# A change to a kernel

A Trainium2 kernel in raw Bass. Each change is traced through the code before it is run; then its result is given, and at the end why.

## The inputs

From the reference program:

~~~python
D_MODEL = 1024
BATCH = 1
SEQ = 512
DEPTH = 1
MLSTM_HEADS = 4
MLSTM_HEAD_DIM = D_MODEL // MLSTM_HEADS
MLSTM_WIDTH = MLSTM_HEADS * MLSTM_HEAD_DIM
MLSTM_CONV = 4
MLSTM_CHUNK = 128
ATTN_GROUPS = ((128, 1), (512, 4), (2048, 16))
ATTN_HEADS_PER_GROUP = 8
ATTN_HEAD_DIM = 64
ATTN_N_GROUPS = len(ATTN_GROUPS)
ATTN_HEADS = ATTN_N_GROUPS * ATTN_HEADS_PER_GROUP
ATTN_WIDTH = ATTN_HEADS * ATTN_HEAD_DIM
ATTN_OUT = ATTN_HEADS_PER_GROUP * ATTN_HEAD_DIM
ATTN_BLOCK = 128
N_BUCKETS = 32
MAX_DISTANCE = 2048
D_FF = -(-8 * D_MODEL // (3 * 256)) * 256
EPS = 1e-6
IN_SIZES = (MLSTM_WIDTH, MLSTM_WIDTH, MLSTM_WIDTH, 2 * MLSTM_HEADS, MLSTM_WIDTH,
            ATTN_WIDTH, ATTN_WIDTH, ATTN_WIDTH, 2 * D_MODEL)
IN_WIDTH = sum(IN_SIZES)
GLA_HEADS = 4
GLA_DK = 128
GLA_DV = 256
GLA_GATE_RANK = 16
GLA_TAU = 16.0
GLA_CHUNK = 64
NSA_HEADS = 8
NSA_GROUPS = 2
NSA_REP = NSA_HEADS // NSA_GROUPS
NSA_DH = 64
NSA_CMP_LEN = 32
NSA_CMP_STRIDE = 16
NSA_SLC_LEN = 64
def setup_inputs(seed=0):
    out = dict(first_inputs(seed))
    for name, value in second_inputs(seed + 1).items():
        if name != "x":
            out[name + "_2"] = value
    return out
def setup_inputs(seed=0):
    import zlib
    import numpy as np
    out = dict(_drawn_inputs(seed))
    spreads = {}
    factors = {'conv_b': 5.586, 'mlstm_norm_g': 4.632, 'nsa_cmp_pe_k_2': 29.98, 'norm_ffn_g': 3.435}
    for name, (base, spread) in spreads.items():
        noise = np.random.default_rng([zlib.crc32(name.encode()), seed]).standard_normal(out[name].shape)
        drawn = base * np.exp(spread * noise) if base else spread * noise
        out[name] = jnp.asarray(drawn.astype(out[name].dtype))
    for name, factor in factors.items():
        out[name] = (out[name] * factor).astype(out[name].dtype)
    return out
~~~

## The kernel

This version passes the check below. Parts that the changes do not touch are left out, as marked.

~~~python
import numpy as np
import concourse.bass as bass
from concourse import mybir
from contextlib import ExitStack
D = 1024
S = 512
DFF = 2816
NR = 3
NW = 3
FFN_PARTS = [(0, 8), (8, 16), (16, 22)]
EPS = 1e-6
NEG = -1e30
COLS = {}
_at = 0
for _name, _n in [("mix_g", 8), ("conv_w", 64), ("conv_b", 16), ("mnorm", 8), ("ffn_g", 8), ("final_g", 8),
                  ("pre2", 8), ("post2", 8), ("fpre2", 8), ("fpost2", 8), ("balpha", 4), ("glag", 2),
                  ("bif", 2), ("eps", 1), ("one", 1), ("nhalf", 4), ("pek", 32), ("pev", 32)]:
    COLS[_name] = _at
    _at += _n
NCOL = _at
CON = {}
_at = 0
# ... lines 23 to 26 left out
NCON = _at
def unit_order():
    u = []
    def add(name, j, k0=0, k=8):
        u.append((name, j, k0, k))
    def ffn(sfx):
        for a, b in FFN_PARTS:
            for t in range(a, b):
                add("gate" + sfx, t)
                add("up" + sfx, t)
            for j in range(8):
                add("down" + sfx, j, a, b - a)
    def head(h):
        for n in ("qm", "km", "vm"):
            for j in (0, 1):
                add(n, 2 * h + j)
    def pair(hp):
        for g in range(3):
            for n in ("qa", "ka", "va"):
                add(n, 4 * g + hp)
# ... lines 47 to 90 left out
_MARKS = []
BUSY_DVE = ("qm", "km", "vm", "om", "qa", "ka", "va", "gb", "nq", "kc", "vc", "ks", "vs",
            "kw", "vw", "mg", "pg", "mn")
class Queue:
    def __init__(self, sem):
        self.sem, self.n, self.items, self.seen = sem, 0, [], {}
    def wait(self, *tokens):
        for t in tokens:
            if t is None:
                continue
            if isinstance(t, list):
                self.wait(*t)
                continue
            sem, v = t
            if self.seen.get(id(sem), 0) < v:
                self.seen[id(sem)] = v
                self.items.append((None, sem, v))
    def op(self, fn, *tokens):
        self.wait(*tokens)
        self.n += 1
        self.items.append((fn, self.sem, 1))
        return (self.sem, self.n)
    def quiet(self, fn, *tokens):
        self.wait(*tokens)
        self.items.append((fn, None, 0))
    def dma(self, fn, chan, *tokens):
        self.wait(*tokens)
        chan[1] += 16
        self.items.append((fn, chan[0], 16))
        return (chan[0], chan[1])
    def last(self):
        return (self.sem, self.n) if self.n else None
    def replay(self, eng):
        for fn, sem, v in self.items:
            if fn is None:
                eng.wait_ge(sem, v)
            elif sem == 'mark':
                _MARKS.append((fn, prev.ins.name))
            elif sem is None:
                prev = fn()
            else:
                prev = fn()
                prev.then_inc(sem, v)
def build(nc, xT_d, wst_d, con_d, col_d, relb_d, oh_d, wa2_d, w2_d, out_d, scr_d):
# ... lines 135 to 137 left out
    ALU = mybir.AluOpType
    ACT = mybir.ActivationFunctionType
    AX = mybir.AxisListType.X
    ctx = ExitStack()
    with ctx:
        def sb(name, shape, dt=f32):
            return ctx.enter_context(nc.sbuf_tensor(name, shape, dt))
        def sem(name):
            return ctx.enter_context(nc.semaphore(name))
        ARN = 20288
        XT = sb("XT", [128, 8, 512])
        HH = sb("HH", [128, 8, 512], r32)
        HL = sb("HL", [128, 8, 512], r32)
        AH = sb("AH", [128, 8, 512], r32)
        AL = sb("AL", [128, 8, 512], r32)
        RAW = sb("RAW", [128, NR, 1024])
        WH = sb("WH", [128, NW, 1024], r32)
        WL = sb("WL", [128, NW, 1024], r32)
        C = sb("C", [128, NCON])
        COL = sb("COL", [128, NCOL])
        AR = sb("AR", [128, ARN])
        PS = ctx.enter_context(nc.psum_tensor("PS", [128, 8, 512], f32))
        PE = Queue(sem("s_pe"))
        AC = Queue(sem("s_act"))
        DV = Queue(sem("s_dve"))
        GP = Queue(sem("s_pool"))
        SP = Queue(sem("s_sp"))
# ... lines 165 to 173 left out
        V, A, T, G = nc.vector, nc.scalar, nc.tensor, nc.gpsimd
        RB = sb("RB", [128, 512])[:, :]
        VT = sb("VT", [128, 512])
        GT = sb("GT", [128, 96])
        RC = sb("RC", [128, 16])
        HX, AX_ = (HH, HL), (AH, AL)
        def f(ap):
            return ap.bitcast(f32)
        def col(name, j=0, p0=0, p1=128, n=1):
            return COL[p0:p1, COLS[name] + j:COLS[name] + j + n]
        def con(name, a=0, b=None, p0=0, p1=128):
            n = {"ident": 128, "big": 128, "mean": 128, "sel": 512, "ba": 512, "bc": 124, "m01": 124, "glam": 64}[name]
            return C[p0:p1, CON[name] + a:CON[name] + (n if b is None else b)]
        class Arena:
            def __init__(self, at):
                self.at = at
            def __call__(self, n):
                o = self.at
                self.at += n
                assert self.at <= ARN, self.at
                return AR[:, o:o + n]
        def ident(n=128):
            return con("ident", 0, n, 0, n)
        def act(out, in_, func, *tok, **kw):
            return AC.op(lambda: A.activation(out, in_, func, **kw), *tok)
        def acopy(out, in_, *tok, scale=1.0):
            return AC.op(lambda: A.activation(out, in_, ACT.Copy, scale=scale), *tok)
        def tt(out, a, b, op, *tok):
            return DV.op(lambda: V.tensor_tensor(out, a, b, op), *tok)
        def ts(out, a, s1, s2, op0, op1, *tok):
            return DV.op(lambda: V.tensor_scalar(out, a, s1, s2, op0, op1), *tok)
        def stt(out, a, s, b, op0, op1, *tok):
            return DV.op(lambda: V.scalar_tensor_tensor(out=out, in0=a, scalar=s, in1=b, op0=op0, op1=op1), *tok)
        def ptt(out, a, b, op, *tok):
            return GP.op(lambda: G.tensor_tensor(out, a, b, op), *tok)
        def vcopy(out, in_, *tok):
            return DV.op(lambda: V.tensor_copy(out, in_), *tok)
        def mm(out, l, r, start, stop, *tok, inc=False):
            fn = lambda: T.matmul(out, l, r, start=start, stop=stop)
            return PE.op(fn, *tok) if inc else PE.quiet(fn, *tok)
        def tp(out, in_, idn, *tok, inc=False):
            fn = lambda: T.transpose(out, in_, idn)
            return PE.op(fn, *tok) if inc else PE.quiet(fn, *tok)
        free = [None] * 8
        class Ring:
            def __init__(self, banks):
                self.banks, self.i = banks, 0
            def take(self):
                b = self.banks[self.i % len(self.banks)]
                self.i += 1
                return b, free[b]
        PR = Ring([0, 1])
        TR = Ring([5, 6])
        SB = [2, 3, 4]
        OB = 7
# ... lines 229 to 231 left out
        def raw_unit(i):
            return order[i][0] in ("w1k", "w1v")
        def load_more(most=1000):
            while len(loaded) < len(order) and most > 0:
                most -= 1
                i = len(loaded)
                if i < NR:
                    waits = []
                elif raw_unit(i - NR):
                    if i - NR not in used:
                        return
                    waits = [used[i - NR]]
                elif i - NR < len(split_done):
                    waits = split_done[i - NR]
                else:
                    return
                k = order[i][3]
                loaded.append(SP.dma(lambda i=i, k=k: nc.sync.dma_start(RAW[:, i % NR, 0:k * 128],
                                                                        wst_d[i, :, 0:k * 128]),
                                     s_raw[i % NR], *waits))
        def split_next():
            i = len(split_done)
            if i >= len(order):
                return
            if raw_unit(i):
                split_done.append([loaded[i]])
                return
            k = order[i][3]
            raw, hi, lo = RAW[:, i % NR, 0:k * 128], WH[:, i % NW, 0:k * 128], WL[:, i % NW, 0:k * 128]
            gone = used.get(i - NW)
            th = acopy(hi, raw, loaded[i], gone)
            low = ptt if i % 2 and order[i][0] in BUSY_DVE else tt
            tl = low(lo, raw, f(hi), ALU.subtract, loaded[i], th, gone)
            split_done.append([th, tl])
            load_more()
        def open_unit(key):
            i = started[0]
            started[0] += 1
            assert order[i] == key, (order[i], key)
            while len(split_done) < min(i + NW, len(order)) and len(split_done) - NW < len(used):
                split_next()
            return i
        class Filler:
            def __init__(self, gens, points):
                self.gens, self.total, self.points = list(gens), 4 * len(gens), points
                self.acc = self.done = 0
            def step(self):
                while self.gens:
                    try:
                        next(self.gens[0])
                        return
                    except StopIteration:
                        self.gens.pop(0)
            def __call__(self, w=1):
                self.acc += w * self.total / self.points
                while self.done < int(self.acc + 1e-6):
                    self.step()
                    self.done += 1
            def drain(self):
                while self.gens:
                    self.step()
                flush(True)
        last_unit = [None]
        pending = []
        hooks = []
        def flush(all_=False):
            n = len(pending)
            for _ in range(n):
                pending.pop(0)()
            if all_ and pending:
                flush(True)
        def together(*gens):
            gens = list(gens)
            while gens:
                for g in list(gens):
                    try:
                        next(g)
                    except StopIteration:
                        gens.remove(g)
        def run(gen):
            try:
                while True:
                    next(gen)
            except StopIteration as e:
                return e.value
        def proj(*a):
            return run(gproj(*a))
        def gproj(name, j, X, xtok, k0=0, nk=8):
            i = open_unit((name, j, k0, nk))
            b, fr = PR.take()
            XH, XL = X
            PE.wait(fr, split_done[i])
            t = None
            for k in range(nk):
                if k == nk - 2 and len(hooks) == 2:
                    hooks.pop(0)()
                wh, wl = WH[:, i % NW, k * 128:(k + 1) * 128], WL[:, i % NW, k * 128:(k + 1) * 128]
                mm(PS[:, b, :], wh, XH[:, k, :], k == 0, False, xtok[k])
                mm(PS[:, b, :], wh, XL[:, k, :], False, False)
                t = mm(PS[:, b, :], wl, XH[:, k, :], False, k == nk - 1, inc=(k == nk - 1))
                if k % 2 and k < nk - 1:
                    if k == nk // 2 - 1:
                        flush()
                    yield
            used[i] = t
            last_unit[0] = t
            flush()
            if hooks:
                yield
            while hooks:
                hooks.pop(0)()
            flush()
            return b, t
        def split_from(bank_or_sb, XH, XL, j, *tok):
            th = acopy(XH[:, j, :], bank_or_sb, *tok)
            tl = tt(XL[:, j, :], bank_or_sb, f(XH[:, j, :]), ALU.subtract, th, *tok)
            return [th, tl]
        s_col = AC.dma(lambda: nc.scalar.dma_start(COL[:, :], col_d), d_col)
        s_c = AC.dma(lambda: nc.scalar.dma_start(C[:, :], con_d), d_con)
        xtok = []
        for j, n in ((0, 1), (1, 1), (2, 2), (4, 2), (6, 2)):
            t = SP.dma(lambda j=j, n=n: nc.sync.dma_start(XT[:, j:j + n, :], xT_d[:, j:j + n, :]), d_x[len(xtok)])
            xtok += [t] * n
            if j < 4:
                load_more(1)
        def mark(name):
            PE.items.append((name, 'mark', 0))
        def fence():
            F = [PE.last(), AC.last(), DV.last(), GP.last()]
            GP.wait(*F)
            AC.wait(*F)
            DV.wait(*F)
            return F
        class Stats:
            def __init__(self, sq, acc):
                self.sq, self.acc, self.n, self.last, self.t, self.rest = sq, acc, 0, [None, None], None, None
            def add(self, src, *tok, scale=1.0):
                q = self.n % 2
                dst = self.acc if self.n == 0 else self.sq[q]
                t1 = act(dst, src, ACT.Square, *tok, self.last[q], scale=scale)
                if self.n == 7:
                    self.rest = (dst, t1)
                else:
                    self.t = t1 if self.n == 0 else ptt(self.acc, self.acc, dst, ALU.add, t1, self.t)
                    self.last[q] = None if self.n == 0 else self.t
                self.n += 1
                return t1
            def fold(self):
                b, fr = TR.take()
                for q in range(4):
                    mm(PS[:, b, q:q + 1], self.acc[:, q * 128:(q + 1) * 128], con("mean", 0, 1), True, False,
                       self.t, fr, s_c)
                    t = mm(PS[:, b, q:q + 1], self.rest[0][:, q * 128:(q + 1) * 128], con("mean", 0, 1), False, True,
                           self.rest[1], inc=(q == 3))
                return b, t
        RBT = [None]
        def broadcast(dst, c, *tok, gone=None):
            b, fr = TR.take()
            for q in range(4):
                x = c[:, q:q + 1]
                x = bass.AP(x.tensor, x.offset, [list(x.ap[0]), [0, 128]])
                t = mm(PS[:, b, q * 128:(q + 1) * 128], x, ident(), True, True, *tok, fr, s_c, inc=(q == 3))
            free[b] = acopy(dst, PS[:, b, :], t, gone)
            return free[b]
        def inverse_root(c, src, *tok):
            t = ts(c, src, EPS, None, ALU.add, ALU.bypass, *tok)
            return t, ptt(c, c, col("nhalf", 0, n=4), ALU.pow, t)
        def norm_hooks(stats, *gone):
            tr = [None]
            def one():
                b, tm = stats.fold()
                free[b], tr[0] = inverse_root(RC[:, 0:4], PS[:, b, 0:4], tm, PE.last())
            def two():
                RBT[0] = broadcast(RB, RC[:, 0:4], tr[0], gone=[DV.last(), GP.last()])
            return [one, two]
        def rms(stats, dst=None, *tok):
            b, tm = stats.fold()
            free[b], t = inverse_root(RC[:, 0:4], PS[:, b, 0:4], tm, PE.last())
            te = broadcast(RB if dst is None else dst, RC[:, 0:4], t, gone=list(tok))
            if dst is None:
                RBT[0] = te
            return te
        def power(dst, src, scale, *tok, n=1):
            t = GP.op(lambda: G.tensor_scalar(dst, src, scale, EPS, ALU.mult, ALU.add), *tok)
            return ptt(dst, dst, col("nhalf", 0, n=n), ALU.pow, t)
        def scaled(dst, b, t, *tok, p0=0, p1=128, scale=None):
            if scale is None:
                return tt(dst, PS[p0:p1, b, :], RB[p0:p1, :], ALU.mult, t, RBT[0], *tok)
            return stt(dst, PS[p0:p1, b, :], scale, RB[p0:p1, :], ALU.mult, ALU.mult, t, RBT[0], *tok)
        def operand(j, src, g, X, *tok):
            th = act(X[0][:, j, :], src, ACT.Copy, *tok, scale=g)
            tl = stt(X[1][:, j, :], src, g, f(X[0][:, j, :]), ALU.mult, ALU.subtract, th, *tok)
            return [th, tl]
        st0 = Stats([AR[:, 0:512], AR[:, 512:1024]], AR[:, 1024:1536])
        GG = COL[:, COLS["pre2"]:COLS["pre2"] + 8]
# ... lines 427 to 437 left out
        DV.wait(s_c)
        hooks.extend(norm_hooks(st0))
        SLOT = [AR[:, 4608 * i:4608 * (i + 1)] for i in range(2)]
        ar = Arena(4608)
# ... lines 442 to 451 left out
        WT = ar(1280)
# ... lines 453 to 459 left out
        conv_free = [None, None]
        def conv(name, h, j):
            b, t = yield from gproj(name, 2 * h + j, HX, htok)
            c = (0 if name == "qm" else 8) + 2 * h + j
            dst = (hq if name == "qm" else hk)[h % 2][:, j * 512:(j + 1) * 512]
            t1 = scaled(xc[:, 4:516], b, t, conv_free[0])
            free[b] = t1
            t2 = DV.op(lambda: V.memset(xc[:, 0:4], 0.0), conv_free[0])
            t3 = ts(yc, xc[:, 1:513], col("conv_w", 4 * c), col("conv_b", c), ALU.mult, ALU.add, t1, t2, conv_free[1])
            for q in range(1, 4):
                t3 = stt(yc, xc[:, 1 + q:513 + q], col("conv_w", 4 * c + q), yc, ALU.mult, ALU.add, t3)
            conv_free[0] = t3
            t4 = act(th_, yc, ACT.Tanh, t3, conv_free[1], scale=0.5)
            def end():
                mq[(h, name, j)] = conv_free[1] = stt(dst, th_, 1.0, yc, ALU.add, ALU.mult, t4, last_att.get(h - 2))
            pending.append(end)
            yield
        vt_free = [None]
        def to_tokens(src, dst3, tsrc, *tok):
            b, fr = TR.take()
            for t_ in range(4):
                x = tp(PS[:, b, t_ * 128:(t_ + 1) * 128], src[:, t_ * 128:(t_ + 1) * 128], ident(), tsrc, fr,
                       inc=(t_ == 3))
            free[b] = vcopy(dst3, PS[:, b, :].rearrange("p (t e) -> p t e", t=4), x, *tok)
            return x, free[b]
        def vproj(h, j):
            b, t = yield from gproj("vm", 2 * h + j, HX, htok)
            t1 = scaled(yf, b, t, vt_free[0])
            free[b] = t1
            def end():
                x, y = to_tokens(yf, hv[h % 2].rearrange("p (t e) -> p t e", t=4)[:, :, j * 128:(j + 1) * 128], t1,
                                 last_att.get(h - 2))
                vt_free[0] = x
                mq[(h, "vm", j)] = y
            pending.append(end)
            yield
        def sig_tile(done, dst, b, t, *tok):
            t0 = scaled(dst, b, t, *tok)
            free[b] = t0
            t1 = act(dst, dst, ACT.Tanh, t0, scale=0.5)
            pending.append(lambda: done(ts(dst, dst, 0.5, 0.5, ALU.mult, ALU.add, t1)))
        so_free = [None, None]
        def oproj(h, j):
            b, t = yield from gproj("om", 2 * h + j, HX, htok)
            sig_tile(lambda x: mq.update({(h, "om", j): x}), so[:, j * 512:(j + 1) * 512], b, t, so_free[j])
            yield
        def head_units(h):
            return ([conv("qm", h, j) for j in (0, 1)] + [conv("km", h, j) for j in (0, 1)] +
                    [vproj(h, j) for j in (0, 1)])
        pair_tok = {}
        pair_last = {}
        pv_free = [None]
        ptmp = xc[:, 0:512]
        def pair_units(hp, tmp, tmpfree):
            sl = SLOT[hp % 2]
            def one(g, kind):
                b, t = yield from gproj(("qa", "ka", "va")[kind], 4 * g + hp, HX, htok)
                o = (3 * g + kind) * 512
                gone = pair_last.get(hp - 2)
                if kind < 2:
                    tk = scaled(sl[:, o:o + 512], b, t, gone, scale=0.125 if kind == 0 else None)
                    free[b] = tk
                else:
                    t1 = scaled(tmp, b, t, tmpfree[0])
                    free[b] = t1
                    def end():
                        x, tk = to_tokens(tmp, sl[:, o:o + 512].rearrange("p (t e) -> p t e", t=4), t1, gone)
                        tmpfree[0] = x
                        pair_tok[hp].append(tk)
                    pending.append(end)
                if kind < 2:
                    pair_tok.setdefault(hp, []).append(tk)
                yield
            return [one(g, k) for g in range(3) for k in range(3)]
        hu = head_units(0)
        PR.banks = [0, 1, 2, 3]
        if_ = []
        def if_unit():
            if_.extend((yield from gproj("if", 0, HX, htok)))
        together(hu[0], hu[1], if_unit())
        r = [x[0:4, :] for x in g4]
        gtk = {}
        def gates(b, t):
            t1 = scaled(r[0], b, t, p0=0, p1=4)
            t2 = scaled(r[1], b, t, p0=32, p1=36)
            free[b] = t2
            t1 = ts(r[0], r[0], col("bif", 0, 0, 4), None, ALU.add, ALU.bypass, t1)
            t2 = ts(r[1], r[1], col("bif", 1, 0, 4), None, ALU.add, ALU.bypass, t2)
            t3 = stt(r[2], r[1], -1.0, r[1], ALU.mult, ALU.max, t2)
            t4 = act(r[2], r[2], ACT.Exp, t3, scale=-1.0)
            t5 = act(r[2], r[2], ACT.Ln, t4, bias=col("one", 0, 0, 4))
            t7 = DV.op(lambda: V.memset(r[3], 1.0))
            yield
            yield
            yield
            t6 = stt(r[1], r[1], 0.0, r[2], ALU.min, ALU.subtract, t5, t2)
            t8 = DV.op(lambda: V.tensor_tensor_scan(r[2], r[3], r[1], 0.0, ALU.mult, ALU.add), t6, t7)
            gtk["a"] = tt(r[0], r[0], r[2], ALU.subtract, t8)
            gtk["M"] = DV.op(lambda: V.tensor_tensor_scan(r[1], r[3], r[0], 0.0, ALU.mult, ALU.max), gtk["a"])
            t11 = tt(r[2], r[2], r[1], ALU.add, gtk["M"])
            gtk["e"] = act(r[2], r[2], ACT.Exp, t11, scale=-1.0)
        tone = [DV.op(lambda i=i: V.memset(hv[i][:, :].rearrange("p (t e) -> p t e", t=4)[:, :, 256:257], 1.0))
                for i in range(2)][-1]
        together(gates(*if_), hu[2])
        for u in hu[3:]:
            run(u)
        flush(True)
        t9, tM, t12 = gtk["a"], gtk["M"], gtk["e"]
        b, fr = TR.take()
        for s in range(4):
            tp(PS[:, b, 4 * s:4 * s + 4], r[0][:, s * 128:(s + 1) * 128], ident(4), t9, fr)
            tc = tp(PS[:, b, 16 + 4 * s:20 + 4 * s], r[2][:, s * 128:(s + 1) * 128], ident(4), t12, inc=(s == 3))
        tcol = vcopy(acol, PS[:, b, 0:16], tc)
        tcol = vcopy(ecol, PS[:, b, 16:32], tc)
        free[b] = tcol
        ar = Arena(0)
        SP.wait(GP.last(), AC.last(), DV.last())
        DV.wait(GP.last())
        tab, oh, vecs = ar(24), ar(1920), ar(1920)
        t0 = SP.dma(lambda: nc.sync.dma_start(tab[0:32, :], relb_d), d_vec)
        t0 = SP.dma(lambda: nc.sync.dma_start(oh[0:33, :], oh_d), d_vec)
        t1 = DV.op(lambda: V.memset(tab[32:33, :], NEG))
        tv = []
        for g in range(3):
            for a, n in ((0, 512), (512, 128)):
                b, fr = TR.take()
                tm = mm(PS[0:24, b, 0:n], tab[0:33, :], oh[0:33, g * 640 + a:g * 640 + a + n], True, True,
                        t0, t1, fr, inc=True)
                free[b] = acopy(vecs[0:24, g * 640 + a:g * 640 + a + n], PS[0:24, b, 0:n], tm)
                tv = free[b]
        tvec = SP.dma(lambda: nc.sync.dma_start(scr_d.rearrange("g h i -> h g i"),
                                                vecs[0:24, :].rearrange("p (g i) -> p g i", g=3)), d_vec, tv)
        AC.wait(tvec)
        DV.wait(tvec)
        ya_tok = [None] * 8
        mark("gates+h0")
        PR.banks = [0, 1]
        mb_free = [None]
        e_free = [None, None]
        wt_free = [None]
        hm_free = [None]
        yf_free = [None]
        ya = VT[:, :]
        for h in range(4):
            units = [oproj(h, j) for j in (0, 1)]
            units += head_units(h + 1) if h < 3 else pair_units(0, ptmp, conv_free)
            filler = Filler(units, 16)
            q, k, v = hq[h % 2], hk[h % 2], hv[h % 2]
            b, fr = TR.take()
            t = mm(PS[:, b, :], con("sel", 128 * h, 128 * h + 128, 0, 4), r[1], True, True, tM, fr, inc=True)
            tmb = acopy(Mb, PS[:, b, :], t, mb_free[0])
            free[b] = tmb
            filler()
            tw = []
            wo = [0, 512, 896, 1152]
            for s in range(4):
                n = 512 - 128 * s
                b = SB[s % 3]
                for c in (0, 1):
# ... lines 619 to 621 left out
                E = Et[s % 2]
# ... lines 623 to 643 left out
            def normed(i, tp_):
                hmv = hm[:, i * 256:(i + 1) * 256]
                return ts(hmv, hmv, stat[:, 32 + 2 * i:33 + 2 * i], rs[:, i:i + 1], ALU.subtract, ALU.mult, tp_)
# ... lines 647 to 692 left out
        F = fence()
# ... lines 694 to 697 left out
        MG = ar(4096)
        MG3 = MG.rearrange("p (j t) -> p j t", j=8)
        BI = [ar(1280), ar(1280)]
        SS = [ar(1280), ar(1280)]
        PT = ar(1280)
# ... lines 703 to 706 left out
        def load_bias(h):
            t = BI[h % 2]
            SP.wait(bias_free[h - 2])
            for g in (1, 2):
                src = bass.AP(scr_d.tensor, scr_d.offset + (g * 24 + g * 8 + h) * 640, [[1, 128], [1, 512]])
                SP.dma(lambda g=g, src=src: nc.sync.dma_start(t[:, (g - 1) * 512:g * 512], src), d_bias[h % 2])
            src0 = bass.AP(scr_d.tensor, scr_d.offset + h * 640, [[1, 128], [1, 256]])
            bias_tok[h] = SP.dma(lambda: nc.sync.dma_start(t[:, 1024:1280], src0), d_bias[h % 2])
        load_bias(0)
        load_bias(1)
        def rev(ap, start, n, outer=None):
            dims = [list(ap.ap[0])] + ([list(outer)] if outer else []) + [[-1, n]]
            return bass.AP(ap.tensor, ap.offset + start, dims)
# ... lines 720 to 738 left out
        def att_a(it):
# ... lines 740 to 743 left out
            W = 128 * (n + 1)
# ... lines 745 to 753 left out
        def att_s(it, toks):
# ... lines 755 to 757 left out
            W = 128 * (n + 1)
# ... lines 759 to 771 left out
            N = 2 * W + W0
            t3 = DV.op(lambda: V.tensor_reduce(nm, Sx[:, 0:N], AX, ALU.max, negate=True), t1, t2, sc_free[par])
            t4 = AC.op(lambda: A.activation(Sx[:, 0:N], Sx[:, 0:N], ACT.Exp, bias=nm, accum_out=l), t3)
            return t4, (par, N, l)
        def transposes(Sx, nblk, tS, filler, first):
            out = []
            m = 0
            while m < nblk:
                if m == 8:
                    filler()
                c = min(4, nblk - m)
                b, fr = TR.take()
                for q in range(c):
                    t = tp(PS[:, b, q * 128:(q + 1) * 128], Sx[:, (m + q) * 128:(m + q + 1) * 128], ident(), tS, fr,
                           inc=(q == c - 1))
                e = acopy if (m // 4 + first) % 2 else vcopy
                free[b] = e(PT[:, m * 128:(m + c) * 128], PS[:, b, 0:c * 128], t, pt_free[0])
                out.append(free[b])
                m += c
            return t, out
        LAST_N = 1
        ORD_N = (3, 0, 2, 1)
# ... lines 794 to 820 left out
            for m, it in enumerate(items):
                fill()
                cur = nxt
                sm = att_a(items[m + 1]) if m + 1 < len(items) else None
                fill()
                t, t2, nxt = att_b(it, *cur, fill, sm)
            pair_last[hp] = t
            fill.drain()
            b, fr = TR.take()
            for n in range(4):
                t = tp(PS[:, b, n * 128:(n + 1) * 128], yb[:, n * 128:(n + 1) * 128], ident(), t2, fr, inc=(n == 3))
            yb_free[0] = t
            yb_tok[hp] = split_from(PS[:, b, :], AH, AL, hp, t, pa_done)
            free[b] = yb_tok[hp]
        pa_done = last_unit[0]
        vt = AR[:, ar.at:ar.at]
        vtmp_free = [None]
        vtmp = yf2 = None
        for hp in range(3):
            run_pair(hp, pair_units(hp + 1, VT[:, :], vtmp_free))
        gb3 = SLOT[0][:, 0:4096].rearrange("p (j t) -> p j t", j=8)
        gtok = [None] * 8
        def gbu(j):
            b, t = yield from gproj("gb", j, HX, htok)
            sig_tile(lambda x: gtok.__setitem__(j, x), gb3[:, j, :], b, t, pair_last[2])
            yield
        run_pair(3, [gbu(j) for j in range(8)])
        mark("attn1")
        PR.banks = [0, 1, 2, 3]
        mt = []
        for j in range(8):
            b, t = proj("pb", j, AX_, yb_tok, 0, 4)
            t1 = tt(gb3[:, j, :], gb3[:, j, :], PS[:, b, :], ALU.mult, t, gtok[j])
            free[b] = t1
            t2 = tt(MG3[:, j, :], MG3[:, j, :], gb3[:, j, :], ALU.add, t1, mtok[j])
            mt.append(split_from(MG3[:, j, :], HH, HL, j, t2))
        xtok = []
        pb_done = last_unit[0]
        nst = Stats([SS[0][:, 0:512], SS[0][:, 512:1024]], SS[1][:, 0:512])
        GP.wait(DV.last(), AC.last(), PE.last())
        htok = []
        for j in range(8):
            b, t = proj("out", j, HX, mt)
            t1 = tt(XT[:, j, :], XT[:, j, :], PS[:, b, :], ALU.add, t)
            free[b] = t1
            xtok.append(t1)
            htok.append(operand(j, XT[:, j, :], col("ffn_g", j), AX_, t1, pb_done))
            nst.add(XT[:, j, :], t1)
        out_done = last_unit[0]
        hooks.extend(norm_hooks(nst))
        mark("pb/out")
        def ffn(sfx, X, Y, htok, ar, dst3, dtok, accumulate, ydone, finished, first=None):
            sg = [ar(512), ar(512)]
            sr = [ar(512), ar(512)]
            pf = [ar(512), ar(512)]
            sgf, srf, pff = [None, None], [None, None], [None, None]
            down_done = ydone
            out = list(dtok)
            for a, e in FFN_PARTS:
                tk = []
                def gate(t_):
                    q = t_ % 2
                    b, t = yield from gproj("gate" + sfx, t_, X, htok)
                    t1 = scaled(sg[q], b, t, sgf[q])
                    free[b] = t1
                    t2 = act(sg[q], sg[q], ACT.Silu, t1)
                    sgf[q] = srf[q] = ptt(sr[q], sg[q], RB, ALU.mult, t2, RBT[0], pff[q])
                    yield
                def up(t_):
                    q = t_ % 2
                    b, t = yield from gproj("up" + sfx, t_, X, htok)
                    t2 = tt(pf[q], sr[q], PS[:, b, :], ALU.mult, t, srf[q], pff[q])
                    free[b] = t2
                    t3 = split_from(pf[q], Y[0], Y[1], t_ - a, t2, down_done)
                    pff[q] = t3
                    tk.append(t3)
                    yield
                rest = [u(t_) for t_ in range(a, e) for u in (gate, up)]
                if a == 0:
                    together(*([first] if first else []), *rest[0:3])
                    rest = rest[3:]
                for u in rest:
                    run(u)
                up_done = last_unit[0]
                for j in range(8):
                    b, t = proj("down" + sfx, j, Y, tk, a, e - a)
                    if accumulate or a > 0:
                        out[j] = tt(dst3[:, j, :], dst3[:, j, :], PS[:, b, :], ALU.add, t, out[j])
                    else:
                        out[j] = vcopy(dst3[:, j, :], PS[:, b, :], t)
                    free[b] = out[j]
                    if e == 22:
                        finished(j, out[j], up_done)
                down_done = last_unit[0]
            return out
        arF = Arena(0)
        nst1 = Stats([arF(512), arF(512)], arF(512))
        nst2 = Stats([arF(512), arF(512)], arF(512))
        R1 = VT[:, :]
        htok2, sqt = [], []
        fence()
        def end1(j, t, up_done):
            htok2.append(operand(j, XT[:, j, :], GG[:, j:j + 1], AX_, t, up_done, tgg))
            nst1.add(XT[:, j, :], t)
            sqt.append(nst2.add(XT[:, j, :], t, scale=col("final_g", j)))
        xtok = ffn("", AX_, HX, htok, arF, XT, xtok, True, out_done, end1)
        def two_norms():
            r1, r2, r12 = RC[:, 0:4], RC[:, 4:8], RC[:, 8:12]
            b, tm = nst1.fold()
            free[b], t1 = inverse_root(r1, PS[:, b, 0:4], tm)
            b, tm = nst2.fold()
            t = tt(r2, PS[:, b, 0:4], r1, ALU.mult, tm, t1)
            free[b] = t
            t = tt(r2, r2, r1, ALU.mult, t)
            t = inverse_root(r2, r2, t)[1]
            t12[0] = tt(r12, r1, r2, ALU.mult, t)
            r1t[0] = t1
        def spread():
            RBT[0] = broadcast(RB, RC[:, 8:12], t12[0], gone=[DV.last(), GP.last()])
            r1t[0] = broadcast(R1, RC[:, 0:4], r1t[0])
        r1t, t12 = [None], [None]
        hooks.extend([two_norms, spread])
        htok = htok2
        down_done = last_unit[0]
        F = fence()
        SP.wait(*F)
        mark("norms2")
        ar = Arena(0)
        EB, ENB, EKD = [ar(512), ar(512)], [ar(512), ar(512)], [ar(512), ar(512)]
        BLK = [AR[:, 0:992], AR[:, 1024:2016]]
        NQ = [ar(512) for _ in range(4)]
        NKC, NVC, NKS, NKW, NVS, NVW = [ar(512) for _ in range(6)]
        nsa_at = ar.at
        qe = [ar(512), ar(512)]
        ke = [ar(512), ar(512)]
        kdt = [ar(512), ar(512)]
        gv = [ar(1024), ar(1024)]
        kd, vtm = ar(512), ar(512)
        rr = ar(1024)
        St = [ar(256), ar(256)]
        attn = ar(256)
        on = ar(1024)
        gst = ar(32)
        yf = ar(512)
        th2 = ar(512)
        wa2 = ar(512)
        alr = ar(512)
        dec = ar(32)
        reset = ar(512)
        CM = sb("CM", [128, 128])
        kcT, vcs = AR[:, 2080:2112], CM[:, 0:128]
        hid, th3, w2s = ar(64), ar(64), ar(256)
        gts = kd
        t0 = SP.dma(lambda: nc.sync.dma_start(wa2[0:16, :], wa2_d), d_b2)
        tw2 = SP.dma(lambda: nc.sync.dma_start(w2s, w2_d), d_w2)
        t_rs = DV.op(lambda: V.memset(reset, 1.0))
        t_rs = DV.op(lambda: V.memset(reset.rearrange("p (n c) -> p n c", c=64)[:, :, 0:1], 0.0), t_rs)
        t_at0 = DV.op(lambda: V.memset(attn, 0.0))
        gq = {}
# ... lines 980 to 983 left out
        XO = AX_
        def small_unit():
            b, t = yield from gproj("small2", 0, XO, htok)
            small["a"] = scaled(alr[0:16, :], b, t, p0=0, p1=16)
            t1 = scaled(gts[0:24, :], b, t, p0=32, p1=56)
            free[b] = t1
            t2 = act(gts[0:24, :], gts[0:24, :], ACT.Tanh, t1, scale=0.5)
            def end():
                b, fr = TR.take()
                for n in range(4):
                    t = tp(PS[:, b, 24 * n:24 * n + 24], gts[0:24, n * 128:(n + 1) * 128], ident(24), t2, fr,
                           inc=(n == 3))
                small["g"] = ts(GT[:, :], PS[:, b, 0:96], 0.5, 0.5, ALU.mult, ALU.add, t)
                free[b] = small["g"]
                kd_free[0] = t
            pending.append(end)
            yield
        def decays(h):
            b, fr = TR.take()
            gone = gq.get((h - 2, "k"))
            t = mm(PS[:, b, :], wa2[0:16, h * 128:(h + 1) * 128], alr[0:16, :], True, True, t0, small["a"], fr,
                   inc=True)
            z, e, w = EB[h % 2], ENB[h % 2], EKD[h % 2]
            w3 = w.rearrange("p (n c) -> p n c", c=64)
            t3 = ts(z, PS[:, b, :], col("balpha", h), None, ALU.add, ALU.bypass, t, gone)
            free[b] = t3
            t4 = stt(e, z, -1.0, z, ALU.mult, ALU.max, t3)
            t5 = act(e, e, ACT.Exp, t4, scale=-1.0)
            t5 = act(e, e, ACT.Ln, t5, bias=col("one"))
            def sums():
                t6 = stt(z, z, 0.0, e, ALU.min, ALU.subtract, t5, t3)
                t7 = DV.op(lambda: V.tensor_tensor_scan(w, reset, z, 0.0, ALU.mult, ALU.add), t6, t_rs)
                t8 = act(z, w, ACT.Exp, t7, scale=1.0 / 16)
                t9 = act(e, w, ACT.Exp, t7, scale=-1.0 / 16)
                def scale():
                    td = vcopy(dec[:, 8 * h:8 * h + 8], z.rearrange("p (n c) -> p n c", c=64)[:, :, 63:64], t8)
                    t10 = tt(w3, w3[:, :, 63:64].to_broadcast([128, 8, 64]), w3, ALU.subtract, t8, t9, t7)
                    t11 = act(w, w, ACT.Exp, t10, scale=1.0 / 16)
                    small[("eb", h)] = tt(z, z, RB, ALU.mult, t8, td, RBT[0])
                    small[("enb", h)] = tt(e, e, RB, ALU.mult, t9, RBT[0])
                    def rest():
                        small[("ekd", h)] = tt(w, w, RB, ALU.mult, t11, RBT[0])
                    pending.append(rest)
                pending.append(scale)
            pending.append(sums)
            return
            yield
# ... lines 1031 to 1040 left out
                def end():
                    x, gq[(h, 2)] = to_tokens(kd, kdt[h % 2].rearrange("p (t e) -> p t e", t=4), t2, g_last[h - 2])
                    kd_free[0] = x
                pending.append(end)
            else:
                j = what - 2
                b, t = yield from gproj("gv", 2 * h + j, XO, htok)
                t1 = scaled(vtm, b, t, vt_free[0])
                free[b] = t1
                def end():
                    x, gq[(h, 3 + j)] = to_tokens(vtm, gv[h % 2].rearrange("p (t e) -> p t e", t=4)
                                                  [:, :, j * 128:(j + 1) * 128], t1, g_last[h - 2])
                    vt_free[0] = x
                pending.append(end)
            yield
        ntok = {}
        def nsa_unit(name, i):
            b, t = yield from gproj(name, i, XO, htok)
            if name == "nq":
                ntok[("nq", i)] = free[b] = scaled(NQ[i], b, t, scale=0.125)
            elif name in ("vs", "vw"):
                t1 = scaled(vtm, b, t, vt_free[0])
                free[b] = t1
                def end():
                    x, ntok[name] = to_tokens(vtm, {"vs": NVS, "vw": NVW}[name].rearrange("p (t e) -> p t e", t=4), t1)
                    vt_free[0] = x
                pending.append(end)
            else:
                ntok[name] = free[b] = scaled({"kc": NKC, "vc": NVC, "ks": NKS, "kw": NKW}[name], b, t)
            yield
        def compress_blocks(c):
            src, pe_ = ((NKC, "pek"), (NVC, "pev"))[c]
            win = bass.AP(src.tensor, src.offset, [list(src.ap[0]), [1, 32], [16, 31]])
            pex = COL[:, COLS[pe_]:COLS[pe_] + 32]
            peb = bass.AP(pex.tensor, pex.offset, [list(pex.ap[0]), [1, 32], [0, 31]])
            ntok[("blk", c)] = tt(BLK[c].rearrange("p (l n) -> p l n", l=32), win, peb, ALU.add,
                                  ntok[("kc", "vc")[c]], gq[(3, 0)], gq[(3, 1)], gq[(3, "k")])
            return
            yield
        def compress_1(c):
            b, fr = PR.take()
            for m in range(4):
                i = open_unit((("w1k", "w1v")[c], m, 0, 8))
                for l in range(8):
                    L = 8 * m + l
                    t = mm(PS[:, b, 0:31], RAW[:, i % NR, l * 128:(l + 1) * 128], BLK[c][:, 31 * L:31 * L + 31],
                           L == 0, L == 31, split_done[i], ntok[("blk", c)], fr, inc=(l == 7))
                used[i] = t
                load_more()
                yield
            h_, x_ = hid[:, 32 * c:32 * c + 31], th3[:, 32 * c:32 * c + 31]
            t2 = act(x_, PS[:, b, 0:31], ACT.Tanh, t, scale=0.5)
            t3 = ts(x_, x_, 0.5, 0.5, ALU.mult, ALU.add, t2)
            free[b] = ntok[("hid", c)] = tt(h_, x_, PS[:, b, 0:31], ALU.mult, t3)
        def compress_2(c):
            h_ = hid[:, 32 * c:32 * c + 31]
            b, fr = TR.take()
            if c == 0:
                t = mm(PS[:, b, 0:31], w2s[:, 0:128], h_, True, True, ntok[("hid", 0)], tw2, fr, inc=True)
                ntok["kcT"] = free[b] = vcopy(kcT[:, 0:31], PS[:, b, 0:31], t)
            else:
                t = mm(PS[0:31, b, 0:128], h_, w2s[:, 128:256], True, True, ntok[("hid", 1)], tw2, fr, inc=True)
                ntok["vcs"] = free[b] = vcopy(vcs[0:31, :], PS[0:31, b, 0:128], t)
            return
            yield
        def gla_units(h):
            return [gla_unit(h, 2), gla_unit(h, 3), gla_unit(h, 0), gla_unit(h, 1)]
        r_free = [None, None]
        th_free = [None]
        def gla_r(h, j):
            b, t = yield from gproj("gr", 2 * h + j, XO, htok)
            rj = rr[:, j * 512:(j + 1) * 512]
            t0_ = scaled(rj, b, t, r_free[j])
            free[b] = t0_
            t1 = act(th2, rj, ACT.Tanh, t0_, th_free[0], scale=0.5)
            def end():
                gq[(h, "r", j)] = th_free[0] = stt(rj, th2, 1.0, rj, ALU.add, ALU.mult, t1)
            pending.append(end)
            yield
        gu = gla_units(0)
        PR.banks = [0, 1, 2, 3]
        together(small_unit(), gu[0], gu[1])
        for u in [decays(0), gla_r(0, 0), gla_r(0, 1)] + gu[2:]:
            run(u)
        flush(True)
        for j in range(8):
            xtok[j] = stt(XT[:, j, :], XT[:, j, :], col("final_g", j), R1, ALU.mult, ALU.mult, xtok[j], htok2[j],
                          r1t[0], sqt[j])
        att_free = [t_at0]
        st_free = [None, None]
        on_free = [None]
        yg_tok = [None] * 8
        yf_free = [None]
        glam = con("glam").bitcast(i32)
        for h in range(4):
            PR.banks = [0, 1]
            units = [gla_r(h, j) for j in (0, 1)] if h else []
            if h < 3:
                units += [decays(h + 1)] + gla_units(h + 1)
            else:
                units += [nsa_unit("kc", 0), nsa_unit("vc", 0), compress_blocks(0), compress_blocks(1),
                          compress_1(0)]
                units += [nsa_unit("nq", i) for i in range(4)] + [compress_1(1), compress_2(0)]
                units += [nsa_unit(n, 0) for n in ("ks", "kw", "vs", "vw")] + [compress_2(1)]
            fill = Filler(units, 19)
            q_, k_, kt_, v_ = qe[h % 2], ke[h % 2], kdt[h % 2], gv[h % 2]
            v3 = v_.rearrange("p (t e) -> p t e", t=4)
            b = SB[0]
            for n in range(8):
                pb, T_ = 64 * (n % 2), n // 2
                t = mm(PS[pb:pb + 64, b, T_ * 64:T_ * 64 + 64], k_[:, n * 64:n * 64 + 64], q_[:, n * 64:n * 64 + 64],
                       True, True, gq[(h, 0)], gq[(h, 1)], free[b], inc=(n == 7))
            mask3 = bass.AP(glam.tensor, glam.offset, [list(glam.ap[0]), [0, 4], [1, 64]])
            ta = DV.op(lambda b=b: V.copy_predicated(attn.rearrange("p (t c) -> p t c", t=4), mask3,
                                                     PS[:, b, 0:256].rearrange("p (t c) -> p t c", t=4)),
                       t, att_free[0])
            free[b] = ta
            tst = None
            for T_ in range(4):
                ob = (OB, SB[0])[T_ % 2]
                up_ = {}
                for n in (2 * T_, 2 * T_ + 1):
                    if n == 7:
                        continue
                    pb = 64 * (n % 2)
                    ub = SB[1 + n % 2]
                    up_[n] = (ub, mm(PS[:, ub, 0:256], kt_[pb:pb + 64, T_ * 128:(T_ + 1) * 128], v3[pb:pb + 64, T_, :],
                                     True, True, gq[(h, 2)], gq[(h, 3)], gq[(h, 4)], free[ub], inc=True))
                fill(1 if T_ else 2)
                if T_:
                    scale_o()
                for n in (2 * T_, 2 * T_ + 1):
                    pb = 64 * (n % 2)
                    t = mm(PS[pb:pb + 64, ob, 0:256], attn[pb:pb + 64, T_ * 64:T_ * 64 + 64], v3[pb:pb + 64, T_, :],
                           True, n == 0, ta, free[ob], inc=True)
                    if n > 0:
                        t = mm(PS[pb:pb + 64, ob, 0:256], q_[:, n * 64:n * 64 + 64], St[(n - 1) % 2], False, True,
                               tst, inc=True)
                        st_free[(n - 1) % 2] = t
                    if n < 7:
                        ub, tu = up_[n]
                        if n == 0:
                            tst = vcopy(St[0], PS[:, ub, 0:256], tu, st_free[0])
                        else:
                            tst = stt(St[n % 2], St[(n - 1) % 2], dec[:, 8 * h + n:8 * h + n + 1],
                                      PS[:, ub, 0:256], ALU.mult, ALU.add, tu, tst, st_free[n % 2])
                        free[ub] = tst
                    fill()
                ss, rs = gst[:, T_:T_ + 1], gst[:, 8 + T_:9 + T_]
                onv = on[:, T_ * 256:(T_ + 1) * 256]
                t1 = AC.op(lambda onv=onv, ss=ss, ob=ob: A.activation(onv, PS[:, ob, 0:256], ACT.Square, accum_out=ss),
                           t, on_free[0])
                t2 = power(rs, ss, 1.0 / 256, t1)
                def scale_o(onv=onv, ob=ob, rs=rs, t2=t2):
                    free[ob] = ts(onv, PS[:, ob, 0:256], rs, 0.5, ALU.mult, ALU.mult, t2)
                    return free[ob]
            g_last[h] = t
            att_free[0] = t
            t3 = scale_o()
            fill(3)
            for j in (0, 1):
# ... lines 1202 to 1216 left out
        F = fence()
# ... lines 1218 to 1222 left out
        MGN = ar(8192)
        MG3 = MGN[:, 0:4096].rearrange("p (j t) -> p j t", j=8)
        SN3 = MGN[:, 4096:8192].rearrange("p (j t) -> p j t", j=8)
        SS = [ar(1056), ar(1056)]
        PT = ar(1280)
# ... lines 1228 to 1233 left out
        SGT = VT[:, :]
        comp_done = None
        def merge_units(j):
            def a():
                b, t = yield from gproj("mg", j, XO, htok)
                sig_tile(lambda x: sgt_free.__setitem__(0, x), SGT, b, t, sgt_free[0], xtok[7])
                yield
            def c():
                b, t = yield from gproj("pg", j, HX, yg_tok)
                mtok[j] = tt(MG3[:, j, :], SGT, PS[:, b, :], ALU.mult, t, sgt_free[0])
                free[b] = mtok[j]
                sgt_free[0] = mtok[j]
                yield
            def d():
                b, t = yield from gproj("mn", j, XO, htok)
                sig_tile(lambda x: stok.__setitem__(j, x), SN3[:, j, :], b, t)
                yield
# ... lines 1251 to 1254 left out
        def nsa_a(it):
            h, n = it
            par = ORD_N.index(n) % 2
            i = h % 4
            p = slice(64 * (h // 4), 64 * (h // 4) + 64)
            W = 128 * (n + 1)
            qv = NQ[i][p, n * 128:(n + 1) * 128]
            ta_ = mm(PS[:, SB[0], 0:W], qv, NKS[p, 0:W], True, True, ntok[("nq", i)], ntok["ks"], free[SB[0]], inc=True)
            tb_ = mm(PS[:, SB[1], 0:W], qv, NKW[p, 0:W], True, True, ntok["kw"], free[SB[1]], inc=True)
            tc_ = mm(PS[:, SB[2], 0:31], qv, kcT[p, 0:31], True, True, tkc, free[SB[2]], inc=True)
            return lambda: nsa_s(it, tb_, tc_)
        def nsa_s(it, tb_, tc_):
            h, n = it
            par = ORD_N.index(n) % 2
            W = 128 * (n + 1)
# ... lines 1270 to 1288 left out
        def nsa_b(it, tS, info, fill, softmax):
# ... lines 1290 to 1292 left out
            W = 128 * (n + 1)
# ... lines 1294 to 1351 left out
        def post(name, src3, stats, ar, then, both=()):
            te = rms(stats, R1, DV.last(), GP.last())
            tmp = [ar(512), ar(512)]
            last = [None, None]
            for j in range(9):
                if j < 8:
                    t = stt(tmp[j % 2], src3[:, j, :], col(name, j), R1, ALU.mult, ALU.mult, te, last[j % 2])
                if j:
                    then(j - 1, last[(j - 1) % 2])
                if j < 8:
                    add = tt if j in both else ptt
                    last[j % 2] = add(XT[:, j, :], XT[:, j, :], tmp[j % 2], ALU.add, t, xtok[j])
        ar = Arena(0)
        ost = Stats([ar(512), ar(512)], ar(512))
        F = [PE.last()]
        ar = Arena(nsa_at + 8192)
        ptm = ar
        OT = MG3
# ... lines 1370 to 1377 left out
        def then2(j, t):
            htok.append(operand(j, XT[:, j, :], col("fpre2", j), HX, t, pn_done))
            sqt.append(act(SN3[:, j, :], XT[:, j, :], ACT.Square, t))
            xtok[j] = t
        post("post2", OT, ost, ptm, then2)
        def squares():
            b, fr = TR.take()
            for j in range(8):
                for q in range(4):
                    t = mm(PS[:, b, q:q + 1], SN3[:, j, q * 128:(q + 1) * 128], con("mean", 0, 1), j + q == 0, j + q == 10,
                           sqt[j], fr, inc=(j == 7 and q == 3))
                if j % 2 and j < 7:
                    yield
            free[b], t = inverse_root(RC[:, 0:4], PS[:, b, 0:4], t)
            def spread2():
                RBT[0] = broadcast(RB, RC[:, 0:4], t, gone=[DV.last(), GP.last()])
            hooks.append(spread2)
        mark("pn,out2,post")
        ar = Arena(0)
        OT = ar(4096).rearrange("p (j t) -> p j t", j=8)
        fst = Stats([ar(512), ar(512)], ar(512))
        def end2(j, t, up_done):
            fst.add(OT[:, j, :], t)
        ffn("2", HX, AX_, htok, ar, OT, [None] * 8, False, out2_done, end2, squares())
        mark("ffn2")
        def store(j, t):
            q, e = ((SP, nc.sync), (AC, nc.scalar))[j % 2]
            store.t.append(q.dma(lambda: e.dma_start(out_d[:, j, :], XT[:, j, :]), d_out[j % 2], t))
# ... lines 1406 to 1411 left out
        def _(eng):
            SP.replay(eng)
        @block.scalar
        def _(eng):
            AC.replay(eng)
        @block.gpsimd
        def _(eng):
            GP.replay(eng)
        @block.vector
        def _(eng):
            DV.replay(eng)
        @block.tensor
        def _(eng):
            PE.replay(eng)
# ... lines 1426 to 1495 left out
    def put(name, vec):
        v = vec.reshape(-1, 128).T
        c[:, COLS[name]:COLS[name] + v.shape[1]] = v
# ... lines 1499 to 1522 left out
def kernel(**inputs):
# ... lines 1524 to 1544 left out
    aps = [nc.dram_tensor(n, arrays[n].shape, f32, kind="ExternalInput").ap()
           for n in ("xT", "wst", "con", "col", "relb", "oh", "wa2", "w2")]
    out = nc.dram_tensor("out", (128, 8, 512), f32, kind="ExternalOutput").ap()
    scr = nc.dram_tensor("scr", (3, 24, 640), f32, kind="Internal").ap()
# ... lines 1549 to 1553 left out
~~~

## The check

Each version is built for the chip and then run in the instruction-level simulator with its race detector on. The run must end, and the outputs must be finite and agree with the reference within bounds. A version can fail by a data race, a semaphore race, a deadlock, NaN or inf, wrong values, a read of memory that it has not written, or a refusal by the build. The simulator fills memory that was never written with NaN and refuses most reads of bytes that still belong to an earlier tile.

## Change 1, to the kernel above

~~~diff
--- before.py
+++ after.py
@@ -308,6 +308,17 @@
                         next(g)
                     except StopIteration:
                         gens.remove(g)
+        def behind_norm(a, b, c, squares=None):
+            for _ in range(4):
+                if squares:
+                    next(squares, None)
+                next(a)
+                next(b)
+            next(c)
+            next(c)
+            hooks.pop(0)()
+            for u in (a, b, c):
+                run(u)
         def run(gen):
             try:
                 while True:
@@ -338,9 +349,6 @@
             flush()
             if hooks:
                 yield
-            while hooks:
-                hooks.pop(0)()
-            flush()
             return b, t
         def split_from(bank_or_sb, XH, XL, j, *tok):
             th = acopy(XH[:, j, :], bank_or_sb, *tok)
@@ -536,7 +544,7 @@
         if_ = []
         def if_unit():
             if_.extend((yield from gproj("if", 0, HX, htok)))
-        together(hu[0], hu[1], if_unit())
+        behind_norm(hu[0], hu[1], if_unit())
         r = [x[0:4, :] for x in g4]
         gtk = {}
         def gates(b, t):
@@ -897,7 +905,7 @@
                     yield
                 rest = [u(t_) for t_ in range(a, e) for u in (gate, up)]
                 if a == 0:
-                    together(*([first] if first else []), *rest[0:3])
+                    behind_norm(*rest[0:3], first)
                     rest = rest[3:]
                 for u in rest:
                     run(u)
@@ -1119,7 +1127,7 @@
             yield
         gu = gla_units(0)
         PR.banks = [0, 1, 2, 3]
-        together(small_unit(), gu[0], gu[1])
+        behind_norm(small_unit(), gu[0], gu[1])
         for u in [decays(0), gla_r(0, 0), gla_r(0, 1)] + gu[2:]:
             run(u)
         flush(True)
~~~

### Trace

1. The hunks in order.
 - Hunk 1 adds `behind_norm(a, b, c, squares=None)`: four `next` calls on `a` and `b` (with `squares` first in each trip), two on `c`, one `hooks.pop(0)()`, then `run` of `a`, `b`, `c`.
 - Hunk 2 removes `while hooks: hooks.pop(0)()` and the second `flush()` from the end of `gproj`.
 - Hunk 3: `hu[0], hu[1], if_unit()` go through `behind_norm` (buffers `xc`, `yc`, `th_`; PSUM banks 0 to 2, TR banks 5 and 6).
 - Hunk 4: the FFN's first three units, with `first` as `squares` (`sg`, `sr`, `pf`).
 - Hunk 5: `small_unit(), gu[0], gu[1]` (`alr`, `gts`, `vtm`).

2. Do the hooks still run, and before `RBT[0]` is read? Take hunk 3, with two hooks and nk = 8. `gproj` yields at k = 1, 3, 5. On the fourth `next(a)`, k = 6 finds `len(hooks) == 2` and pops `one`. After k = 7 one hook is left, so `if hooks: yield` stops `a` there. `b` stops at the same place with no pop. `next(c)` twice covers k = 0 to 3. Then `hooks.pop(0)()` runs `two`, which sets `RBT[0]`. Only afterwards does `run(a)` reach `scaled`. For the second FFN, `squares` yields at j = 1, 3, 5, and its fourth `next` ends it after `hooks.append(spread2)`; the `None` default absorbs the stop. `a` then finds one hook and yields. The printed hooks are all consumed, which closes this.

3. Weight slots: `c` now opens after `a` and `b` have set `used[0]` and `used[1]`. `open_unit` for i = 2 wants `min(5, ...)` splits. It has three, and 3 - 3 = 0 < 2 holds, so units 3 and 4 are split. `gone = used.get(i - NW)` gives `used[0]` and `used[1]`, both present. Slots 0 and 1 of WH and WL are overwritten only after their matmuls, closed by `th = acopy(hi, raw, loaded[i], gone)`.

4. Could the earlier splits deadlock with `two`? The broadcast's copy waits on `DV.last()`, now possibly the unit 4 split, which waits on `used[1]`. That matmul stands ahead of the broadcast on the PE queue. Every token returned by `op` comes from an instruction already issued, so the waits form no cycle.

5. Banks: with `PR.banks = [0, 1, 2, 3]`, three consecutive takes give three different banks, and `fold` and `broadcast` use TR banks 5 and 6. No new sharing in hunk 3.

6. What did the removed second `flush()` order? Start with nested pending work. `decays` queues `sums`, then `scale`, then `rest`. At h = 0, `gla_r(0, 0)` flushes at k = 3 (`sums`) and at its end (`scale`, which sets `eb` and `enb`). `gla_r(0, 1)` at k = 3 runs `rest`, setting `ekd`. `gu[2]` and `gu[3]` come later. In the loop the two `gv` units of `gla_units` give the same three flushes. `gla_unit` is partly left out, but the keys exist before its q and k units run.

7. Next, hunk 5, where `gu[0]` and `gu[1]` both write `vtm`. `run(a)` leaves `small_unit`'s `end` pending. `run(b)` resumes `gu[0]`, writes `vtm` and appends its `end`. `run(c)` still has k = 4 to 7 to do, and the surviving `flush()` after `last_unit[0] = t` runs both. So `vt_free[0] = x` is set before `gu[1]` executes `scaled(vtm, b, t, vt_free[0])`. The shared buffer here sits between `b` and `c`, and the final flush closes it.

8. Hunk 3 has its shared buffers between `a` and `b`. Both are `conv("qm", 0, j)`, j = 0 and 1, and both use `xc`, `yc` and `th_` with no index. The guards are `conv_free[0]`, set inline by `conv_free[0] = t3`, and `conv_free[1]`, set only inside `end()`: `mq[(h, name, j)] = conv_free[1] = stt(dst, th_, 1.0, yc, ...)`. Does `end` of j = 0 run before j = 1 uses the buffers?

9. Trace `run(a)`: it resumes after `if hooks: yield`, returns, issues `scaled` into `xc`, the memset, `t3 = ts(yc, ...)`, three `stt` on `yc`, and `t4 = act(th_, yc, ACT.Tanh, t3, conv_free[1], scale=0.5)` on ScalarE. It then appends `end` and finishes. `pending` is now [end of j = 0], and `conv_free[1]` is still `None`.

10. Trace `run(b)`: it also resumes after `if hooks: yield`. The next line is now `return b, t`; the flush that stood between is gone. `scaled(xc[:, 4:516], ...)` waits on PE, `RBT[0]` and `conv_free[0]`. Then `ts(yc, xc[:, 1:513], ..., t1, t2, conv_free[1])` is issued with `conv_free[1]` equal to `None`.

11. Is VectorE held behind j = 0's tanh by any other wait? The waits placed on DV since then are j = 1's PE token, `RBT[0]` (a ScalarE copy issued before the tanh) and DV's own tokens. None names `t4` of j = 0. The only wait on it is in `end` of j = 0, still unissued. So VectorE rewrites `yc` while ScalarE may be reading `yc` for j = 0's tanh. The Trainium skill's architecture page states that engines run in parallel and synchronise only through semaphores, so nothing orders the pair.

12. The fault continues. j = 1's tanh writes `th_`, waiting only on j = 1's `t3`, as `conv_free[1]` is `None`. `end` of j = 0 is flushed at the end of `c`, waiting on j = 0's `t4`; it reads `th_` with no order against j = 1's tanh. Its `yc` operand already holds j = 1's convolution, since DV's queue placed those writes first. So `hq[0]`'s first half would also receive wrong numbers.

13. Could the old order have been equally exposed? There, `together` resumed `hu[1]` through `gproj`'s second `flush()`, which ran `end` of j = 0 and set `conv_free[1]` before j = 1 touched `yc`. The removed line was the order. The k = 3 flush of `c` ran before `a` had appended anything, so it does not replace it.

14. Hunk 4 briefly: `gate` and `up` append nothing to `pending`, and their guards `sgf`, `srf`, `pff` are set inline. `gate(0)` runs to its end before `up(0)` reads `srf[0]`, and `gate(1)` uses index 1. This closes.

15. Weighing: the first call of `behind_norm` leaves the tanh's read of `yc` (ScalarE) and the next write of `yc` (VectorE) without any wait, on every schedule, and `th_` likewise. Wrong values in `hq` follow from the same cause, but the unordered accesses occur earlier, at the second convolution's first write, and the race detector is on. The forecast is a data race on the convolution scratch buffers.

Verdict before the run: it fails with a data race (chance of passing: 4 in 100).

### Result

The version failed with a data race.

~~~text
RaceCondition: Single-core race (core 0)
WRITE(AR) without proper synchronization with prior op READ(AR) which is Activation instruction #25, but this WRITE is only synchronized with Activation instructions through #24.
Prior Instruction I-1130 : ACT Activation wait:S[s_dve]>=19 out=[dt.float32@AR_set+12812:[[20288, 128], [1, 512]]] in=[dt.float32@AR_set+12300:[[20288, 128], [1, 512]], 0, 0.5, 0] func=ActivationFunctionType.Tanh  update:S[s_act]++1
Current Instruction I-3813 : DVE TensorScalarPtr wait:S[s_dve]>=21 out=[dt.float32@AR_set+12300:[[20288, 128], [1, 512]]] in=[dt.float32@AR_set+11785:[[20288, 128], [1, 512]], dt.float32@COL_set+12:[[222, 128], [1, 1]], dt.float32@COL_set+73:[[222, 128], [1, 1]]] op0=AluOpType.mult reverse0=False op1=AluOpType.add reverse1=False apply_transpose=False is_tensor_scalar_addr=False is_scalar_tensor_tensor=False is_tensor_tensor_scan=False negate_second_output=False  update:S[s_dve]++1
~~~

## Trying a fix

Steps 8 to 11 and 13 found it. Activation #25 is j = 0's tanh reading `yc` at 12300 and writing `th_` at 12812; the unordered write is j = 1's `ts` on `yc`, as COL+12 and COL+73 give c = 1. Removing the second `flush()` left `conv_free[1]` unset.

~~~diff
--- before.py
+++ after.py
@@ -350,4 +350,5 @@
             if hooks:
                 yield
+            flush()
             return b, t
         def split_from(bank_or_sb, XH, XL, j, *tok):
~~~

When `run(b)` resumes, the restored `flush()` runs j = 0's `end`, so `conv_free[1]` guards `yc` and `th_`. Without hooks, `gproj` flushes as in the passing kernel. `behind_norm` stays and the drain loop stays removed; all printed hooks are still consumed before `RBT[0]` is read. The remaining risk is a second fault in the early splits of units 3 and 4 or in left-out callers. Their printed tokens form no cycle, so a pass is likely. Chance of passing: 91 in 100.

The patched version passed the check.

The passing run confirms that the restored `flush()` closes the race, and no second fault showed; the patched version was not run on a chip. It cures the fault: j = 1's `ts` now waits for j = 0's `end`. It gives up one removed line, in every `gproj` call rather than only between `run(a)` and `run(b)`. `behind_norm` and the removed hook loop stay; no hunk was tested alone.

## Why change 1 failed

The rule is that a guard protects a shared buffer only if its token is set before the next user's waits are recorded. It comes from `Queue.wait`, which records each token as it stands at the call and skips `None`. Before the change, `gproj`'s second `flush()` ran the first `end` as the second unit resumed. The two accesses are unordered on a chip too: the Trainium skill's architecture page says that engines run in parallel and synchronise only through semaphores.

The trace in hindsight. Steps 9 to 11 decided it, and they hold; step 13 named the removed line that had kept the order.

Step 12's follow-on, `th_` overwritten and the first `end` reading the second convolution, follows from the code but is not in the message. The patched version lacks it, since the restored `flush()` issues that `end` before the second unit touches either buffer.

Step 6 noted that `gla_unit` is partly left out and argued that the nested closures do not need the removed flush. The patched version restores that flush in every call, so its pass does not test that argument. Its pass does cover `behind_norm` and the removed hook loop together, and the simulator met no fault at the places that steps 2 to 5 look at.

To carry over. When a change removes a flush of deferred closures, check each closure that sets a reuse token for a shared scratch buffer: it must still run before the next unit reads that token, unless another wait orders the two uses.
